# A change to a kernel

A Trainium2 kernel in raw Bass for eight cores. Each change is traced through the code before it is run; then its result is given, and at the end why.

## The inputs

From the reference program:

~~~python
D_MODEL = 1024
BATCH = 1
SEQ = 1024
DEPTH = 2
DEC_BATCH = 8
DEC_SEQ = 4
PAST_LEN = 2048
PAGE_SIZE = 128
D_MIX = D_MODEL
D_A = D_MIX // 2
HEAD_A = 64
N_HEADS_A = D_A // HEAD_A
LORA_W = 64
LORA_A = 64
LORA_G = 128
D_A_PROJ = 3 * D_A + LORA_W + LORA_A + LORA_G
SPLITS_A = (D_A, 2 * D_A, 3 * D_A, 3 * D_A + LORA_W, 3 * D_A + LORA_W + LORA_A)
D_B = D_MIX - D_A
S5_GROUP = 16
N_GROUPS_B = D_B // S5_GROUP
S5_STATE = 64
D_IN_AB = D_A_PROJ + D_B
HEAD_C = 128
HALF_C = HEAD_C // 2
N_HEADS_C = D_MIX // HEAD_C
SCALE_C = HALF_C ** -0.5
Q_BLOCK = 128
D_FF = 4 * D_MODEL
RMS_EPS = 1e-6
GN_EPS = 64e-5
DECAY_SCALE = math.exp(-0.5)
LAMBDA_INIT = 0.8 - 0.6 * math.exp(-0.3 * 1)
NEG_INF = -1e30
F32 = jnp.float32
kernel_name = 'hybrid_rwkv7_s5_diffattn_decoder_step'
~~~

The reference program's inputs, by name, type and shape, before any split over the cores:

~~~text
x_prompt: float32 [1, 1024, 1024]
x_sample: float32 [8, 4, 1024]
state_shift: float32 [8, 1792]
state_wkv: float32 [8, 8, 64, 64]
state_ssm_re: float32 [8, 32, 64]
state_ssm_im: float32 [8, 32, 64]
cache_k: float32 [160, 128, 8, 128]
cache_v: float32 [160, 128, 8, 128]
page_table: int32 [8, 16]
c_prompt: float32 [1, 1024]
c_sample: float32 [8, 1024]
norm_mix: float32 [2, 1024]
norm_mlp: float32 [2, 1024]
norm_f: float32 [1024]
w_ada: float32 [2, 1024, 6144]
b_ada: float32 [2, 6144]
w_out: float32 [2, 1024, 1024]
w_up: float32 [2, 1024, 4096]
w_down: float32 [2, 4096, 1024]
w_in_ab: float32 [1024, 2304]
rwkv_mu: float32 [1792]
rwkv_w0: float32 [512]
rwkv_w_up: float32 [64, 512]
rwkv_a0: float32 [512]
rwkv_a_up: float32 [64, 512]
rwkv_g_up: float32 [128, 512]
rwkv_k_k: float32 [512]
rwkv_k_a: float32 [512]
rwkv_r_k: float32 [8, 64]
rwkv_lnx_w: float32 [512]
rwkv_lnx_b: float32 [512]
s5_lam_re: float32 [32, 64]
s5_lam_im: float32 [32, 64]
s5_log_dt: float32 [32]
s5_b_re: float32 [32, 64, 16]
s5_b_im: float32 [32, 64, 16]
s5_c_re: float32 [32, 16, 64]
s5_c_im: float32 [32, 16, 64]
s5_d: float32 [32, 16]
s5_w_glu: float32 [512, 512]
s5_b_glu: float32 [512]
diff_w_qkv: float32 [1024, 3072]
diff_lq1: float32 [64]
diff_lk1: float32 [64]
diff_lq2: float32 [64]
diff_lk2: float32 [64]
diff_subln: float32 [128]
~~~

## The kernel

This version passes the check below. Parts that the changes do not touch are left out, as marked.

~~~python
import math
from contextlib import ExitStack
import numpy as np
import concourse.bass as bass
from concourse import mybir
F32 = mybir.dt.float32
I32 = mybir.dt.int32
F32R = mybir.dt.float32r
ALU = mybir.AluOpType
ACT = mybir.ActivationFunctionType
AX = mybir.AxisListType
P = 128
# ... lines 13 to 27 left out
C64 = 64
# ... lines 29 to 35 left out
EPS, GN_EPS = 1e-6, 64e-5
# ... lines 37 to 94 left out
    before = [i for i in range(n) if slot_of(i) == slot_of(n)]
# ... lines 96 to 123 left out
KIND = {step: kind for kind, steps in {
# ... lines 125 to 131 left out
    "post": "mean_sum centered qo_sq var_sum var_read gn_std qn_used gate_sum mix_tile",
# ... lines 133 to 163 left out
    def when(self, *step):
        if self.known is None:
            return self.sem("first_build"), 1
        name, value = self.known[step]
        return self.sem(name), value
# ... lines 169 to 196 left out
N_ALL = N_PAIR * N_TILE
N_POST = 6
# ... lines 199 to 201 left out
def slots():
    for s in range(-TILE_LAG, TILE_LAG * (N_ALL - 1) + N_STAGE + N_POST):
# ... lines 204 to 208 left out
        post = (g, t) if 0 <= g < N_ALL and t < N_POST else None
        step = s - SAMPLE_FIRST if 0 <= s - SAMPLE_FIRST < SAMPLE_STEPS else None
        yield s, old, new, prep, post, step
# ... lines 212 to 215 left out
        steps = [("z", j + 1, *divmod(i, KT)) for i in range(3 * len(CHUNKS) * KT)]
# ... lines 217 to 227 left out
    bank, before, last, u = {}, {}, {6: None, 7: None}, 0
# ... lines 229 to 249 left out
class Memory:
    def __init__(self, nc, ctx):
# ... lines 252 to 288 left out
        self.core = sb("core_sb", [P, 1 + CORES])
# ... lines 290 to 293 left out
        self.eps = sb("eps", [P, 4])
        self.banks = ctx.enter_context(nc.psum_tensor("banks", [P, 8, 512], F32))
# ... lines 296 to 311 left out
        self.S, self.S1 = r.take(C64), r.take(C64)
# ... lines 313 to 329 left out
        self.RN, self.KN, self.SQo, self.RV = (r.take(P) for _ in range(4))
# ... lines 331 to 444 left out
    sig, when = led.sig, led.when
# ... lines 446 to 475 left out
def gpsimd_program(nc, block, led, m, a, o):
    sig, when = led.sig, led.when
    @block.gpsimd
    def _(pool):
# ... lines 480 to 515 left out
        do(nc.gpsimd.memset(m.eps[:, 0:1], EPS))
        do(nc.gpsimd.memset(m.eps[:, 1:2], GN_EPS))
        do(nc.gpsimd.memset(m.eps[:, 2:3], LN_SCALE / 2), ("masks",))
# ... lines 519 to 586 left out
def tensor_program(nc, block, led, m):
    sig, when = led.sig, led.when
    banks = m.banks
    @block.tensor
    def _(pe):
# ... lines 592 to 758 left out
        for s, old, new, prep, post, step in slots():
# ... lines 760 to 762 left out
            tensor_rwkv_around(pe, led, m, mm, s % TILE_LAG, prep, post)
# ... lines 764 to 930 left out
    sig, when = led.sig, led.when
    j, _, cols = place(g)
    banks, p = m.banks, g % 2
# ... lines 934 to 939 left out
    def cell(bank, ch, i, n=1):
# ... lines 941 to 985 left out
    elif stage == S_F:
        pe.wait_ge(*when("d8_added", g))
        pe.wait_ge(*when("d8_copied", g))
        pe.wait_ge(*when("tm_ready", g))
        for h, u in enumerate(us):
            for ch, cs in enumerate(HALF):
                mm(cell(b, ch, 2 + h), PW[cs, 0, u, :], FF[cs, u, :])
            for ch, cs in enumerate(HALF):
                last = mm(cell(c, ch, h), m.G4[cs, p, h, A_KK, :], TM[cs, p, 2, HALF[h]])
        last.then_inc(*sig("pe", ("f4p", g)))
    elif stage in (S_L1, S_M1):
        lv = int(stage == S_M1)
        pe.wait_ge(*when("f_level", g, lv))
        if stage == S_L1 and g:
            pe.wait_ge(*when("o_read", g - 1, 0))
        for h, u in enumerate(us):
            for ch, cs in enumerate(HALF):
                mm(cell(a, ch, h), FF[cs, u, :], m.eye[cs, :])
            for ch, cs in enumerate(HALF):
                last = mm(cell(b, ch, h), m.G3[cs, p, h, 1 + lv, :], FF[cs, u, :])
        last.then_inc(*sig("pe", ("level_p1", g, lv)))
    elif stage in (S_L2, S_M2):
        lv = int(stage == S_M2)
        pe.wait_ge(*when("level_copied", g, lv))
        pe.wait_ge(*when("level_copied_t", g, lv))
        for h, u in enumerate(us):
            for ch, cs in enumerate(HALF):
                last = mm(cell(b, ch, 2 + h), FT[cs, u, :], PW[cs, 0, u, :])
        last.then_inc(*sig("pe", ("level_p2", g, lv)))
    elif stage == S_XY:
        pe.wait_ge(*when("f_level", g, 2))
        pe.wait_ge(*when("rhs_ready", g))
        for h, u in enumerate(us):
            for ch, cs in enumerate(HALF):
                last = mm(cell(c, ch, 2 * h, 2), FF[cs, u, :], m.RHS[cs, p, h, :, :])
        last.then_inc(*sig("pe", ("xy", g)))
    elif stage == S_ZQ:
        pe.wait_ge(*when("xy_copied", g))
        X, Y = XY[:, p, 0, :, :], XY[:, p, 1, :, :]
        def each(i, lhs, rhs, start=True, stop=True):
            for h, ch in units:
                cs = HALF[ch]
                ins = mm(cell((b, c)[ch], h, i), lhs(cs, h), rhs(cs, h), start, stop)
            return ins
        def gram(i):
            return lambda cs, h: m.G4[cs, p, h, i, :]
        def turned(i):
            return lambda cs, h: TM[cs, p, i, HALF[h]]
        each(0, lambda cs, h: X[cs, h, :], gram(A_RB))
        each(1, turned(2), gram(A_RK), True, False)
        each(1, lambda cs, h: Y[cs, h, :], gram(A_RB), False, True)
        each(2, lambda cs, h: X[cs, h, :], turned(1))
        each(3, turned(0), turned(2), True, False)
        each(3, turned(1), lambda cs, h: Y[cs, h, :], False, True).then_inc(*sig("pe", ("zq", g)))
    else:
        ch = stage - S_C0
        bank, k = (a, b)[ch], g % N_TILE
        if ch == 0:
            pe.wait_ge(*when("zt_ready", g))
            pe.wait_ge(*when("q_copied", g))
            if g + 1 < N_ALL:
                pe.wait_ge(*when("tm_ready", g + 1))
        pe.wait_ge(*when("state", j, 2 * k + ch))
        for hs in HALF:
            mm(banks[hs, bank, C64:P], m.QTD[hs, 2 * p + ch, 1, :], m.S[hs, :])
        for hs in HALF:
            last = mm(banks[hs, bank, 0:C64], m.S[hs, :], m.ZTt[hs, p, 64 * ch:64 * ch + 64])
        last.then_inc(*sig("pe", ("state_new", g, ch)))
def tensor_rwkv_around(pe, led, m, mm, i, prep, post):
    sig, when = led.sig, led.when
    around, g, q = m.banks[:, 5, :], prep and prep[0], post and post[0]
    def sums(at, lhs, rhs, step):
        mm(around[:, at * P:at * P + P], lhs, rhs).then_inc(*sig("pe", step))
    if i == 1:
        if post:
            pe.wait_ge(*when("qo_sq", q))
            sums(1, m.bd1[:, :], m.SQo, ("var_sum", q))
        if prep:
            if g:
                pe.wait_ge(*when("bon", g - 1))
            pe.wait_ge(*when("prep_sq", g))
            sums(0, m.bd1[:, :], m.SQ, ("kk_sum", g))
    elif i == 3:
        if post:
            pe.wait_ge(*when("var_read", q))
        if prep:
            pe.wait_ge(*when("kk_clamped", g))
            sums(2, m.bd1[:, :], m.RK, ("bonus_sum", g))
        if post:
            j, _, cols = place(q)
            sums(3, m.lorw[:, 1, j * P:j * P + P], m.sgd[:, cols], ("gate_sum", q))
    elif i == TILE_LAG - 1 and post:
        pe.wait_ge(*when("rw_free", q))
        sums(0, m.bd1[:, :], m.QO[:, q % 2, :], ("mean_sum", q))
def tensor_few(pe, led, m, mm, tr, step):
    sig, when = led.sig, led.when
    bank = m.banks[:, 7, :]
    rows = m.banks[0:N16, 7, :]
    halves = (slice(0, C64), slice(C64, P))
    A_KK, A_RK, D_T, A_RB = range(4)
    units = [(j, h, hs) for j in range(N_PAIR) for h, hs in enumerate(halves)]
    if step == 1:
        pe.wait_ge(*when(*unit_free(LAST_ON[7])))
        pe.wait_ge(*when("few_lc"))
        pe.wait_ge(*when("s0_in"))
        mm(bank[:, 0:N16], m.bd1[:, :], m.few_sq)
        mm(bank[:, N16:2 * N16], m.bd1[:, :], m.few_rk)
        for j in range(N_PAIR):
            last = tr(bank[:, 64 + j * C64:64 + j * C64 + C64], m.SOUT[:, 1, j * P:j * P + P])
        last.then_inc(*sig("pe", ("few_sums",)))
    elif step == 5:
        pe.wait_ge(*when("few_ready"))
        for i, src in enumerate((m.few_kb[:, 0, :], m.few_kb[:, 1, :], None, m.few_kr[:, 0, :])):
            last = tr(rows[:, i * P:i * P + P], m.few_v if src is None else src)
        last.then_inc(*sig("pe", ("few_turned",)))
    elif step == 7:
        pe.wait_ge(*when("few_copied"))
        for h in range(2):
            for i in range(2):
                mm(rows[:, h * 80 + 32 * i:h * 80 + 32 * i + 32].rearrange("p (i t) -> p i t", i=2), m.few_kah[:, h, i, :], m.few_kr)
            last = mm(rows[:, h * 80 + 64:h * 80 + 80], m.few_kr[:, 0, :], m.few_kah[:, h, 1, :])
        last.then_inc(*sig("pe", ("few_grams",)))
    elif step == 9:
        pe.wait_ge(*when("few_masked"))
        for h in range(2):
            mm(rows[:, h * N16:h * N16 + N16], m.fewG[:, h, D_T, :], m.fewG3[:, h, :])
            last = mm(rows[:, 64 + h * C64:64 + h * C64 + C64], m.fewG[:, h, A_KK, :], m.fewM[:, 2, halves[h]])
        last.then_inc(*sig("pe", ("few_d2",)))
    elif step == 11:
        pe.wait_ge(*when("few_d2_copied"))
        for h in range(2):
            last = mm(rows[:, h * N16:h * N16 + N16], m.few_pw[:, h, :], m.few_ff[:, h, :])
        last.then_inc(*sig("pe", ("few_d4",)))
    elif step == 13:
        pe.wait_ge(*when("few_f"))
        for h in range(2):
            last = mm(rows[:, h * P:h * P + P], m.few_ff[:, h, :], m.fewRHS[:, h, :, :])
        last.then_inc(*sig("pe", ("few_xy",)))
    elif step == 15:
        pe.wait_ge(*when("few_xy_copied"))
        zz, qq = (bank[:, 32 * i:32 * i + 32].rearrange("p (h t) -> p h t", h=2) for i in range(2))
        mm(zz, m.fewXY[:, 0, :, :], m.fewG[:, :, A_RB, :])
        mm(qq, m.fewM[:, 2, :], m.fewG[:, :, A_RK, :], True, False)
        mm(qq, m.fewXY[:, 1, :, :], m.fewG[:, :, A_RB, :], False, True)
        for j, h, hs in units:
            last = mm(bank[hs, 64 + j * C64:64 + j * C64 + C64], m.fewXY[:, 0, h, :], m.fewKB[:, 1, j, hs])
        last.then_inc(*sig("pe", ("few_zq",)))
    elif step == 17:
        pe.wait_ge(*when("few_zq_copied"))
        for j, h, hs in units:
            out = bank[hs, j * C64:j * C64 + C64]
            mm(out, m.fewKB[:, 0, j, hs], m.fewM[:, 2, hs], True, False)
            mm(out, m.fewKB[:, 1, j, hs], m.fewXY[:, 1, h, :], False, True)
        for j, h, hs in units:
            last = mm(bank[hs, 256 + j * TS:256 + j * TS + TS], m.few_s[hs, j, :], m.few_zt[hs, j * TS:j * TS + TS])
        last.then_inc(*sig("pe", ("few_du",)))
    elif step == 19:
        pe.wait_ge(*when("few_du_copied"))
        for j, h, hs in units:
            mm(bank[hs, j * C64:j * C64 + C64], m.few_tt[hs, j, :], m.few_s[hs, j, :])
        mm(bank[:, 256:256 + N16], m.bd1[:, :], m.few_qo).then_inc(*sig("pe", ("few_state",)))
    elif step == 21:
        pe.wait_ge(*when("few_square"))
        mm(bank[:, 0:N16], m.bd1[:, :], m.few_sq)
        for j in range(N_PAIR):
            last = mm(bank[:, N16 + j * TS:N16 + j * TS + TS], m.lorw[:, 1, j * P:j * P + P], m.sgd[:, TP:T])
        last.then_inc(*sig("pe", ("few_var",)))
    elif step == 24:
# ... lines 1154 to 1158 left out
    sig, when = led.sig, led.when
    banks = m.banks
# ... lines 1161 to 1251 left out
    sig, when = led.sig, led.when
    banks = m.banks
# ... lines 1254 to 1320 left out
def vector_program(nc, block, led, m):
    sig, when = led.sig, led.when
    banks, v = m.banks, nc.vector
    vec = m.vec
    @block.vector
    def _(ve):
# ... lines 1327 to 1332 left out
        def ts(out, x, s1, o1, s2=None, o2=None, steps=()):
            do(v.tensor_scalar(out, x, s1, None, o1) if o2 is None else v.tensor_scalar(out, x, s1, s2, o1, o2), *steps)
        def stt(out, x, s, y, o1, o2, *steps):
# ... lines 1336 to 1345 left out
        V_ = dict(ve=ve, do=do, tt=tt, ts=ts, stt=stt, cp=cp, red=red)
# ... lines 1347 to 1429 left out
        def z_mixed(n, c, bank, *steps):
# ... lines 1431 to 1433 left out
            def add(t, cnt, src, *done):
                stt(Z[:, t:t + cnt], src, mu, Z[:, t:t + cnt], ALU.mult, ALU.add, *done)
# ... lines 1436 to 1456 left out
        for s, old, new, prep, post, step in slots():
            for tile in (old, new):
                if tile:
                    vector_rwkv_stage(led, m, V_, *tile)
            if prep:
                vector_rwkv_prep(led, m, V_, *prep)
            if post:
                vector_rwkv_post(led, m, V_, *post)
            if step is not None:
                vector_few(led, m, V_, step)
            fill(late)
            late = PLAN.get(s, ())
        vector_s5(nc, led, m, V_)
# ... lines 1470 to 1482 left out
        def residual_tile(k, gate):
# ... lines 1484 to 1487 left out
            stt(two, banks[:, s:s + 2, 0:CH], gate[:, 0:1], two, ALU.mult, ALU.add)
            stt(x[:, 2 * CH:TP], banks[:, s + 2, 0:TAIL], gate[:, 0:1], x[:, 2 * CH:TP], ALU.mult, ALU.add)
            return n, x[:, TP:T], banks[:, s + 2, TAIL:TAIL + NS], gate[:, 1:2]
        def residual(n, x, ps, gate, *steps):
            stt(x, ps, gate, x, ALU.mult, ALU.add, ("set_free", n), *steps)
# ... lines 1493 to 1539 left out
        def own_rows(dst, block, n, *steps):
            ts(dst, block(0), m.core[:, 1:2], ALU.mult)
            for c in range(1, n):
                stt(dst, block(c), m.core[:, 1 + c:2 + c], dst, ALU.mult, ALU.add, *(steps if c == n - 1 else []))
# ... lines 1544 to 1564 left out
        for s in range(H_C + 1):
# ... lines 1566 to 1572 left out
            if s >= 1:
# ... lines 1574 to 1578 left out
                stt(P0, P1, st[:, 8:9], P0, ALU.mult, ALU.add, ("probs", s - 1))
        vector_sample_attention(nc, led, m, V_)
# ... lines 1581 to 1586 left out
        stt(m.oo, m.oo, m.st[:, 0, 0:1], m.ro, ALU.mult, ALU.mult, ("o_normed",))
# ... lines 1588 to 1619 left out
def masked_grams(m, tt, stt, p, full, single, g):
# ... lines 1621 to 1624 left out
    stt(F, m.G4[:, p, :, 2, :], -1.0, mid(m.eye, 2), ALU.mult, ALU.add, ("f_first", g))
def vector_rwkv_stage(led, m, V_, g, stage):
    ve, do, tt, ts, stt, cp = (V_[x] for x in ("ve", "do", "tt", "ts", "stt", "cp"))
    when, banks, p = led.when, m.banks, g % 2
    j, k, _ = place(g)
    a, b, c = 4, 2 * p, 2 * p + 1
    KR1, QO = m.KR[:, g % 3, 1, :], m.QO[:, p, :]
    us = slice(2 * p, 2 * p + 2)
    F, PW = m.FF[:, us, :], m.PW
    def cells(bank, first=0):
        return banks[:, bank, first * C64:first * C64 + P].rearrange("p (u t) -> p u t", t=C64)
    if stage == S_TM:
        ve.wait_ge(*when("grams", g))
        masked_grams(m, tt, stt, p, banks[:, b:c + 1, 0:256].rearrange("p h (i t) -> p h i t", t=C64),
                     banks[:, b:c + 1, 256:256 + C64], g)
    elif stage == S_D2:
        ve.wait_ge(*when("d2", g))
        cp(PW[:, 0, us, :], cells(b), ("d2_copied", g))
    elif stage == S_D4:
        ve.wait_ge(*when("d4", g))
        tt(F, F, cells(b, 2), ALU.add)
        cp(PW[:, 0, us, :], cells(b), ("d4_copied", g))
    elif stage == S_D8:
        ve.wait_ge(*when("d8", g))
        tt(F, F, cells(b, 2), ALU.add, ("d8_added", g))
    elif stage == S_F:
        ve.wait_ge(*when("f4p", g))
        tt(F, F, cells(b, 2), ALU.add, ("f_level", g, 0))
    elif stage in (S_L1, S_M1):
        lv = int(stage == S_M1)
        ve.wait_ge(*when("level_p1", g, lv))
        cp(PW[:, 0, us, :], cells(b), ("level_copied", g, lv))
    elif stage in (S_L2, S_M2):
        lv = int(stage == S_M2)
        ve.wait_ge(*when("level_p2", g, lv))
        tt(F, F, cells(b, 2), ALU.subtract, ("f_level", g, lv + 1))
    elif stage == S_ZQ:
        ve.wait_ge(*when("zq", g))
        tt(m.ZTt[:, p, 0:C64], KR1[:, 0:C64], banks[:, b, 0:C64], ALU.add, ("zt_first", g))
        ve.wait_ge(*when("q_first", g))
        tt(m.ZTt[:, p, C64:P], KR1[:, C64:P], banks[:, c, 0:C64], ALU.add, ("zt_ready", g))
    elif stage in (S_C0, S_C1):
        ch = stage - S_C0
        q, bank = 2 * k + ch, (a, b)[ch]
        Q, _, D = (m.QTD[:, 2 * p + ch, i, :] for i in range(3))
        if ch == 0:
            ve.wait_ge(*when("q_copied", g))
        stt(m.S1, m.S, m.E1[:, g % 3, ch, C64:C64 + 1], D, ALU.mult, ALU.add)
        ve.wait_ge(*when("state_new", g, ch))
        if q == 2 * N_TILE - 1:
            tt(m.SF[:, j, :], m.S1, banks[:, bank, C64:P], ALU.add)
            do(m.nc_vector.memset(m.S, 0.0), ("state", j + 1, 0))
        else:
            tt(m.S, m.S1, banks[:, bank, C64:P], ALU.add, ("state", j, q + 1))
        tt(QO[:, ch * C64:ch * C64 + C64], banks[:, bank, 0:C64], Q, ALU.add, ("o_read", g, ch), *([("rw_free", g)] if ch else []))
def vector_rwkv_prep(led, m, V_, g, r):
    ve, do, tt, ts, stt, cp = (V_[x] for x in ("ve", "do", "tt", "ts", "stt", "cp"))
    when, around, p, M = led.when, m.banks[:, 5, :], g % 2, ALU.mult
    j, k, cols = place(g)
    Zr, Zk, Zv = (m.Z[:, j % 2, i, cols] for i in range(3))
    KA, KB, KR, E1 = m.KA[:, p, :, :], m.KB[:, p, :, :], m.KR[:, g % 3, :, :], m.E1[:, g % 3, :, :]
    def chunks(ap):
        return ap.rearrange("p (c t) -> p c t", c=2)
    if r == 0:
        if k == 0:
            ve.wait_ge(*when("lw_ready", j))
        do(m.nc_vector.tensor_tensor_scan(m.Lc, m.rowm, m.LWA[:, 0, j, cols], 0.0, M, ALU.add), ("prep_lc", g))
    elif r == 1:
        ve.wait_ge(*when("prep_am", g))
        tt(KA[:, 0, :], m.Am, Zk, M)
        stt(m.RK, Zr, m.vec("rwkv_r_k", j), KA[:, 0, :], M, M, ("rk_ready", g))
    elif r == 2:
        ve.wait_ge(*when("kk_sum", g))
        ts(m.RN, around[:, 0:P], KK_MIN, ALU.max, steps=[("kk_clamped", g)])
        ve.wait_ge(*when("e_l", g))
        tt(chunks(KR[:, 1, :]), chunks(Zr), E1[:, :, 1:C64 + 1], M)
    elif r == 4:
        ve.wait_ge(*when("kk_norm", g))
        stt(m.KN, Zk, m.vec("rwkv_k_k", j), m.RN, M, M)
        tt(KA[:, 1, :], m.KN, m.LWA[:, 1, j, cols], M)
        tt(chunks(KR[:, 0, :]), chunks(m.KN), E1[:, :, 0:C64], M)
        ve.wait_ge(*when("bonus_sum", g))
        tt(m.BON[:, g % 4, :], around[:, 2 * P:3 * P], Zv, M, ("bon", g))
    elif r == 5:
        tt(KA, KA, mid(m.E2, 2), M)
        tt(KB.rearrange("p i (c t) -> p i c t", c=2), KA.rearrange("p i (c t) -> p i c t", c=2),
           E1[:, :, C64:C64 + 1].unsqueeze(1).to_broadcast([P, 2, 2, C64]), M, ("prep_done", g))
def vector_rwkv_post(led, m, V_, g, t):
    ve, tt, stt = (V_[x] for x in ("ve", "tt", "stt"))
    when, around, QO = led.when, m.banks[:, 5, :], m.QO[:, g % 2, :]
    j, _, cols = place(g)
    if t == 1:
        ve.wait_ge(*when("mean_sum", g))
        stt(QO, around[:, 0:P], -1.0 / C64, QO, ALU.mult, ALU.add, ("centered", g))
    elif t == 5:
        ve.wait_ge(*when("gn_std", g))
        tt(QO, QO, m.RV, ALU.mult, ("qn_used", g))
        stt(QO, QO, m.vec("rwkv_lnx_w", j), m.BON[:, g % 4, :], ALU.mult, ALU.add)
        ve.wait_ge(*when("gate_sum", g))
        stt(m.mT[:, j, cols], QO, m.vec("rwkv_lnx_b", j), around[:, 3 * P:4 * P], ALU.add, ALU.mult, ("mix_tile", g),
            *([("rwkv_done",)] if g == N_ALL - 1 else []))
def vector_few(led, m, V_, step):
    ve, do, tt, ts, stt, cp = (V_[x] for x in ("ve", "do", "tt", "ts", "stt", "cp"))
    when, M, A = led.when, ALU.mult, ALU.add
    bank, rows = m.banks[:, 7, :], m.banks[0:N16, 7, :]
    halves = (slice(0, C64), slice(C64, P))
    def z(i):
        return m.fewZ[:, :, i, :]
    def four(ap):
        return ap.rearrange("p (j t) -> p j t", j=N_PAIR)
    def per_pair(name):
        r = VEC[name][0]
        return rep(m.vecT[:, r:r + N_PAIR], TS)
    LW, LA = m.LWA[:, 0, :, TP:T], m.LWA[:, 1, :, TP:T]
    E1 = m.few_e1
    if step == 0:
        cp(four(m.few_e2), LW)
        do(m.nc_vector.tensor_tensor_scan(m.few_lc, m.few_row, m.few_e2, 0.0, M, A))
        tt(four(m.few_kn), z(1), per_pair("rwkv_k_k"), M)
        tt(m.few_sq, m.few_kn, m.few_kn, M)
        ts(four(m.few_rn), LA, -1.0, A)
        tt(four(m.few_rn), four(m.few_rn), per_pair("rwkv_k_a"), M)
        stt(four(m.few_ka[:, 0, :]), four(m.few_rn), 1.0, z(1), A, M)
        tt(four(m.few_rk), z(0), four(m.few_ka[:, 0, :]), M)
        tt(four(m.few_rk), four(m.few_rk), per_pair("rwkv_r_k"), M)
        cp(four(m.few_v), z(2), ("few_lc",))
    elif step == 2:
        ve.wait_ge(*when("few_sums"))
        ts(m.few_rn, bank[:, 0:N16], KK_MIN, ALU.max, steps=[("few_clamped",)])
        tt(m.few_bon, bank[:, N16:2 * N16], m.few_v, M)
        cp(m.few_s, bank[:, 64:64 + N_PAIR * C64].rearrange("p (j v) -> p j v", j=N_PAIR))
    elif step == 4:
        ve.wait_ge(*when("few_norm"))
        tt(m.few_kn, m.few_kn, m.few_rn, M)
        tt(four(m.few_kr[:, 0, :]), four(m.few_kn), E1[:, :, 0:TS], M)
        tt(four(m.few_kr[:, 1, :]), z(0), E1[:, :, 1:TS + 1], M)
        tt(four(m.few_ka[:, 1, :]), four(m.few_kn), LA, M)
        tt(m.few_ka, m.few_ka, mid(m.few_e2, 2), M)
        wc = E1[:, :, TS:TS + 1].unsqueeze(1).to_broadcast([P, 2, N_PAIR, TS])
        tt(m.few_kb.rearrange("p i (j t) -> p i j t", j=N_PAIR), m.few_ka.rearrange("p i (j t) -> p i j t", j=N_PAIR), wc, M)
        for h in range(2):
            ts(m.few_kah[:, h, :, :], m.few_ka, m.half[:, h:h + 1], M, steps=[("few_ready",)] if h else ())
    elif step == 6:
        ve.wait_ge(*when("few_turned"))
        cp(m.fewM, rows.rearrange("p (i c) -> p i c", i=4), ("few_copied",))
        cp(m.fewRHS[:, :, 0, :], m.fewM[:, 3, :].rearrange("p (h v) -> p h v", h=2))
        rows_of = m.few_rows.unsqueeze(2).to_broadcast([N16, N_PAIR, P])
        for i in range(2):
            tt(m.fewKB[:, i, :, :], mid(m.fewM[:, i, :], N_PAIR), rows_of, M)
    elif step == 8:
        ve.wait_ge(*when("few_grams"))
        full = rows[:, 0:160].rearrange("p (h x) -> p h x", h=2)
        tt(m.fewG, full[:, :, 0:64].rearrange("p h (i t) -> p h i t", i=4),
           m.msk4[:, 0:4, :].unsqueeze(1).to_broadcast([N16, 2, 4, N16]), M)
        tt(m.fewG3, full[:, :, 64:80], mid(m.msk4[:, 4, :], 2), M)
        stt(m.few_ff, m.fewG[:, :, 2, :], -1.0, mid(m.ident[0:N16, 0:N16], 2), M, A, ("few_masked",))
    elif step == 10:
        ve.wait_ge(*when("few_d2"))
        cp(m.few_pw, rows[:, 0:2 * N16].rearrange("p (h t) -> p h t", h=2))
        cp(m.fewRHS[:, :, 1, :], rows[:, 64:64 + P].rearrange("p (h v) -> p h v", h=2), ("few_d2_copied",))
    elif step == 12:
        ve.wait_ge(*when("few_d4"))
        tt(m.few_ff, m.few_ff, rows[:, 0:2 * N16].rearrange("p (h t) -> p h t", h=2), A, ("few_f",))
    elif step == 14:
        ve.wait_ge(*when("few_xy"))
        ts(m.fewXY, rows[:, 0:256].rearrange("p (h i v) -> p i h v", h=2, i=2), -1.0, M, steps=[("few_xy_copied",)])
    elif step == 16:
        ve.wait_ge(*when("few_zq"))
        for h, hs in enumerate(halves):
            tt(m.few_zt[hs, :], m.few_kr[hs, 1, :], bank[hs, h * N16:h * N16 + N16], A)
            cp(m.few_qt[hs, :], bank[hs, 32 + h * N16:32 + h * N16 + N16])
        cp(m.few_tt, bank[:, 64:64 + N_PAIR * C64].rearrange("p (j v) -> p j v", j=N_PAIR), ("few_zq_copied",))
    elif step == 18:
        tt(m.few_s1, m.few_s, E1[:, :, TS:TS + 1].to_broadcast([P, N_PAIR, C64]), M)
        ve.wait_ge(*when("few_du"))
        tt(m.few_s1, m.few_s1, bank[:, 0:N_PAIR * C64].rearrange("p (j v) -> p j v", j=N_PAIR), A)
        tt(m.few_qo, bank[:, 256:256 + N16], m.few_qt, A, ("few_du_copied",))
    elif step == 20:
        ve.wait_ge(*when("few_state"))
        tt(m.few_s1, m.few_s1, bank[:, 0:N_PAIR * C64].rearrange("p (j v) -> p j v", j=N_PAIR), A)
        stt(m.few_qo, bank[:, 256:256 + N16], -1.0 / C64, m.few_qo, M, A)
# ... lines 1806 to 1816 left out
def vector_s5(nc, led, m, V_):
    when = led.when
    ve, do, tt, ts, stt, cp = (V_[x] for x in ("ve", "do", "tt", "ts", "stt", "cp"))
    banks, v = m.banks, nc.vector
    A, S, M = ALU.add, ALU.subtract, ALU.mult
# ... lines 1822 to 1837 left out
    stt(TH, W2, -TWO_PI_HI, TH, M, A)
    stt(TH, W2, -TWO_PI_LO, TH, M, A)
# ... lines 1840 to 1897 left out
    for R, I in ((m.EC, m.ES), (m.FC, m.FS)):
# ... lines 1899 to 1958 left out
    for q in range(4):
# ... lines 1960 to 1963 left out
        for gg in range(8):
            g = 8 * q + gg
            stt(m.Tm[:, gg, :], m.ident[:, :], DC[:, g:g + 1], banks[:, 4 + gg // 4, (gg % 4) * P:(gg % 4) * P + P], M, A,
# ... lines 1967 to 1996 left out
def vector_sample_attention(nc, led, m, V_):
    when = led.when
    ve, do, tt, ts, stt, cp, red = (V_[x] for x in ("ve", "do", "tt", "ts", "stt", "cp", "red"))
    banks, v, ident = m.banks, nc.vector, m.ident
# ... lines 2001 to 2065 left out
def scalar_program(nc, block, led, m, a):
    sig, when = led.sig, led.when
    banks, vec = m.banks, m.vec
    @block.scalar
    def _(ac):
# ... lines 2071 to 2074 left out
        def act(out, x, f, *steps, bias=0.0, scale=1.0, accum=None):
            kw = {"accum_out": accum} if accum is not None else {}
            do(nc.scalar.activation(out, x, f, bias=bias, scale=scale, **kw), *steps)
# ... lines 2078 to 2109 left out
        def bias_rows(n, bank):
            layer, s = n // 24, (n % 24) * 2
            for h in range(2):
                act(m.modT[:, layer, s + h, :], banks[:, bank, 256 + h * 16:256 + h * 16 + ND], ACT.Identity,
                    *([("mod_biased", n)] if h else []), bias=m.bT[:, layer * 48 + s + h:layer * 48 + s + h + 1])
# ... lines 2115 to 2124 left out
        def roots(dst, step, **kw):
            n, s = next_set()
            act(m.eps[:, 3:4], m.eps[:, 0:1], ACT.Ln)
            ac.wait_ge(*when("set_done", n))
            for c, (t0, t1) in enumerate(CHUNKS):
                act(dst[:, t0:t1], banks[:, s + c, 0:t1 - t0], ACT.Ln, *([("set_free", n)] if c == 2 else []), **kw)
            act(dst, dst, ACT.Exp, step, scale=-0.5)
        def squares(layer, w, between=None):
# ... lines 2133 to 2139 left out
            if (layer, w) != (0, 0):
                roots(m.rstd, ("std", (layer, w)), bias=m.eps[:, 0:1])
        squares(0, 0)
        modulation(0, ADA_FIRST)
        roots(m.rstd, ("std", (0, 0)), bias=m.eps[:, 0:1])
        ac.wait_ge(*when("gain", 0, 0))
        for k in range(KT):
            ac.wait_ge(*when("h_scaled", 0, 0, k))
            h, G, sh = m.hT[:, k, :], m.gain[:, 0, 0, k, :], m.modT[:, 0, SH_M + k, :]
            for i, cols in enumerate((slice(0, TP), slice(TP, T))):
                act(h[:, cols], h[:, cols], ACT.Identity,
                    *([("h_ready", 0, 0, k)] + ([("h_ready", 0, 0)] if k == KT - 1 else []) if i else []),
                    bias=sh[:, i:i + 1], scale=G[:, i:i + 1])
        def z_scaled(n, c, bank):
# ... lines 2154 to 2160 left out
            act(Z[:, t0:t1], banks[:, bank, 0:t1 - t0], ACT.Copy, ("z_scaled", n, c), scale=m.keep[:, zi:zi + 1])
# ... lines 2162 to 2189 left out
        def decay_row(j, i):
# ... lines 2191 to 2194 left out
            for c, (t0, t1) in enumerate(CHUNKS):
                act(m.LWA[:, i, j, t0:t1], banks[:, s + c, 0:t1 - t0], ACT.Sigmoid,
                    *([("set_free", n), *([("lw_ready", j)] if i else [])] if c == 2 else []),
                    bias=vec(("rwkv_w0", "rwkv_a0")[i], j))
# ... lines 2199 to 2212 left out
        for s, old, new, prep, post, step in slots():
# ... lines 2214 to 2218 left out
            if post:
                scalar_rwkv_post(ac, led, m, act, *post)
            if s % TILE_LAG == 3:
                scalar_rwkv_roots(ac, led, m, act, prep[0] if prep else None, post[0] if post else None)
# ... lines 2223 to 2230 left out
        for i, (bank, cnt) in enumerate(((0, 512), (1, 512), (2, 512), (3, 256))):
            cp(m.shout[:, i * 512:i * 512 + cnt], banks[0:ND, bank, 0:cnt], *([("shout_ready",)] if i == 3 else []))
        c = m.c
        def crow(k):
# ... lines 2235 to 2243 left out
            act(dst[64:128], src[64:128], ACT.Copy, ("crow_copied", k), scale=sign)
        for i in range(U_UNITS):
# ... lines 2246 to 2257 left out
            if i == 9:
                ac.wait_ge(*when("angles"))
                act(c["MAG8"], c["W1"], ACT.Exp, scale=float(L8))
# ... lines 2261 to 2332 left out
        for ft in range(4):
# ... lines 2334 to 2337 left out
            for c, (t0, t1) in enumerate(CHUNKS):
                act(m.sT[:, t0:t1], banks[:, s + c, 0:t1 - t0], ACT.Sigmoid, *([("glu_sig", ft), ("set_free", n)] if c == 2 else []),
                    bias=vec("s5_b_glu", ft))
# ... lines 2341 to 2343 left out
        def split_norm(layer, w):
            for k in range(KT):
                ac.wait_ge(*when("h_scaled", layer, w, k))
                u, G, sh = m.sq[:, k % 2, :], m.gain[:, layer, w, k, :], m.modT[:, layer, (SH_M, SH_F)[w] + k, :]
                for i, cols in enumerate((slice(0, TP), slice(TP, T))):
                    act(u[:, cols], u[:, cols], ACT.Identity, bias=sh[:, i:i + 1], scale=G[:, i:i + 1])
# ... lines 2350 to 2398 left out
        for i in range(4):
            ac.wait_ge(*when("own_done", i))
            act(m.qo[:, 2 * i:2 * i + 2, :], banks[:, i % 4, 0:2 * TO].rearrange("p (h t) -> p h t", h=2), ACT.Copy,
                ("own_free", i), *([("q_own",)] if i == 3 else []), scale=0.125)
# ... lines 2403 to 2406 left out
        for s in range(H_C + 2):
            for c in range(2):
# ... lines 2409 to 2414 left out
                if s < H_C:
# ... lines 2416 to 2418 left out
                    act(m.Pp[:, s % 3, c, :], row, ACT.Exp, ("scores_free", s, c), bias=st[:, 2 + c:3 + c],
                        accum=st[:, 4 + c:5 + c])
                if s >= 2 and c == 1:
                    ac.wait_ge(*when("o_done", h))
                    cp(m.oo[:, h, 0:OWN], banks[:, 6 + s % 2, 0:P], ("o_copied", h))
        scalar_sample_attention(nc, ac, led, m, act, cp)
        ac.wait_ge(*when("oT_done"))
        act(m.sqo, m.oo, ACT.Square, ("o_sq",))
        ac.wait_ge(*when("o_summed"))
        ro = m.ro.rearrange("p k t -> p (k t)").rearrange("p (c t) -> p c t", c=3)
        act(ro, banks[:, 4:7, 0:KT * TO // 3], ACT.Ln, scale=float(D // P), bias=m.eps[:, 0:1])
        act(ro, ro, ACT.Exp, ("o_std",), scale=-0.5)
        def own_std(step):
            ac.wait_ge(*when("own_x", step))
            act(m.sqo, m.xo, ACT.Square, ("own_squares", step))
            ac.wait_ge(*when("own_summed", step))
            act(m.ro[:, 0, :], banks[:, 4, 0:TO], ACT.Ln, bias=m.eps[:, 0:1])
            act(m.ro[:, 0, :], m.ro[:, 0, :], ACT.Exp, ("own_std", step), scale=-0.5)
        own_std("mlp")
        i = 8
        for q in range(4):
            for k in range(4):
                ac.wait_ge(*when("own_done", i))
                act(m.mo[:, 2 * k:2 * k + 2, :], banks[:, i % 4, 0:2 * TO].rearrange("p (h t) -> p h t", h=2), ACT.Relu,
                    ("own_free", i), ("own_relu", i))
                i += 1
            i += 4
        own_std("final")
        ac.wait_ge(*when("y_turned_rows"))
        cp(m.yout[:, 0, :], banks[:, 0:2, :].rearrange("p b c -> p (b c)"))
        cp(m.yout[0:NS, 1, :], banks[0:NS, 2:4, :].rearrange("p b c -> p (b c)"), ("y_rows",))
def scalar_rwkv_stage(ac, led, m, act, cp, g, stage):
    when, banks, p = led.when, m.banks, g % 2
    a, b, c = 4, 2 * p, 2 * p + 1
    us = slice(2 * p, 2 * p + 2)
    def cells(bank):
        return banks[:, bank, 0:P].rearrange("p (u t) -> p u t", t=C64)
    if stage == S_D2:
        ac.wait_ge(*when("d2", g))
        cp(m.PW[:, 1, us, :], cells(c), ("d2_copied_t", g))
        ac.wait_ge(*when("tm_turned", g))
        cp(m.TM[:, p, :, :], banks[:, a, :].rearrange("p (i f) -> p i f", i=4), ("tm_ready", g))
    elif stage == S_D4:
        ac.wait_ge(*when("d4", g))
        cp(m.PW[:, 1, us, :], cells(c), ("d4_copied_t", g))
    elif stage == S_D8:
        ac.wait_ge(*when("d8", g))
        cp(m.PW[:, 0, us, :], cells(c), ("d8_copied", g))
    elif stage == S_F:
        ac.wait_ge(*when("f4p", g))
        cp(m.RHS[:, p, :, 1, :], banks[:, c, 0:2 * C64].rearrange("p (h v) -> p h v", h=2))
        cp(m.RHS[:, p, :, 0, :], m.TM[:, p, 3, :].rearrange("p (h v) -> p h v", h=2), ("rhs_ready", g))
    elif stage in (S_L1, S_M1):
        lv = int(stage == S_M1)
        ac.wait_ge(*when("level_p1", g, lv))
        cp(m.FT[:, us, :], cells(a), ("level_copied_t", g, lv))
    elif stage == S_XY:
        ac.wait_ge(*when("xy", g))
        act(m.XY[:, p, :, :, :], banks[:, c, 0:256].rearrange("p (h i v) -> p i h v", h=2, i=2), ACT.Copy, ("xy_copied", g), scale=-1.0)
    elif stage == S_ZQ:
        ac.wait_ge(*when("zq", g))
        cp(m.QTD[:, 2 * p + 1, :, :], banks[:, c, C64:256].rearrange("p (i t) -> p i t", t=C64), ("q_first", g))
        ac.wait_ge(*when("zt_first", g))
        cp(m.QTD[:, 2 * p, :, :], banks[:, b, C64:256].rearrange("p (i t) -> p i t", t=C64), ("q_copied", g))
def scalar_rwkv_prep(ac, led, m, act, g, r):
    when = led.when
    j, k, cols = place(g)
    if r == 0:
        if g:
            ac.wait_ge(*when("prep_done", g - 1))
        c = (k * P + P - 1) // CH
        ac.wait_ge(*(when("z_copied", j, 3 + c) if j else when("z_ready", z_number(0, 1))))
        act(m.SQ, m.Z[:, j % 2, 1, cols], ACT.Square, ("prep_sq", g), scale=m.vec("rwkv_k_k", j))
        act(m.Am, m.LWA[:, 1, j, cols], ACT.Identity, ("prep_am", g), scale=m.vec("rwkv_k_a", j), bias=m.kac[:, j:j + 1])
    elif r == 1:
        ac.wait_ge(*when("prep_lc", g))
        if g >= 3:
            ac.wait_ge(*when("rw_free", g - 3))
        act(m.E1[:, g % 3, :, 1:C64 + 1], m.Lc.rearrange("p (c t) -> p c t", c=2), ACT.Exp, scale=-DECAY)
        act(m.E2, m.Lc, ACT.Exp, ("e_l", g), scale=DECAY)
def scalar_rwkv_post(ac, led, m, act, g, t):
    when = led.when
    if t == 1:
        ac.wait_ge(*when("centered", g))
        act(m.SQo, m.QO[:, g % 2, :], ACT.Square, ("qo_sq", g))
def scalar_rwkv_roots(ac, led, m, act, prep, post):
    when = led.when
    if prep is not None:
        ac.wait_ge(*when("kk_clamped", prep))
        act(m.RN, m.RN, ACT.Ln, scale=KK_SCALE)
    if post is not None:
        if post:
            ac.wait_ge(*when("qn_used", post - 1))
        ac.wait_ge(*when("var_sum", post))
        act(m.RV, m.banks[:, 5, P:2 * P], ACT.Ln, ("var_read", post), scale=1.0 / C64, bias=m.eps[:, 1:2])
    if prep is not None:
        act(m.RN, m.RN, ACT.Exp, ("kk_norm", prep), scale=-0.5, bias=m.eps[:, 2:3])
    if post is not None:
        act(m.RV, m.RV, ACT.Exp, ("gn_std", post), scale=-0.5)
def scalar_few(ac, led, m, act, step):
    when, bank = led.when, m.banks[:, 7, :]
    lc = m.few_lc.rearrange("p (j t) -> p j t", j=N_PAIR)
    if step == 1:
        ac.wait_ge(*when("few_lc"))
        act(m.few_e1[:, :, 1:TS + 1], lc, ACT.Exp, scale=-DECAY)
        act(m.few_e2, m.few_lc, ACT.Exp, ("few_exp",), scale=DECAY)
    elif step == 3:
        ac.wait_ge(*when("few_clamped"))
        act(m.few_rn, m.few_rn, ACT.Ln, scale=KK_SCALE)
        act(m.few_rn, m.few_rn, ACT.Exp, ("few_norm",), scale=-0.5, bias=m.eps[:, 2:3])
    elif step == 22:
        ac.wait_ge(*when("few_var"))
        act(m.few_rv, bank[:, 0:N16], ACT.Ln, scale=1.0 / C64, bias=m.eps[:, 1:2])
        act(m.few_rv, m.few_rv, ACT.Exp, ("few_std",), scale=-0.5)
def scalar_sample_attention(nc, ac, led, m, act, cp):
    when = led.when
    banks = m.banks
    for b in range(NB):
        for p in range(N_PAGES):
            e = b * N_PAGES + p
            ac.wait_ge(*when("page_turned", e, 0))
            if e >= 2:
                ac.wait_ge(*when("page_scored", e - 2))
            cp(m.KTp[:, p % 2, 0:4, :], banks[:, 4, :].rearrange("p (h k) -> p h k", h=4), ("page_copied", e, 0))
        ac.wait_ge(*when("s_max", b))
        ss = m.ss
        if b:
            ac.wait_ge(*when("pts_done", b - 1))
        act(m.Ps[:, 0:2048], banks[:, 0:4, :].rearrange("p b k -> p (b k)"), ACT.Exp, bias=ss[:, 3:4],
            accum=ss[:, 4:5])
        act(m.Ps[:, 2048:2048 + NS], m.Sn[:, 0:NS], ACT.Exp, ("s_exp", b), bias=ss[:, 3:4], accum=ss[:, 5:6])
_OUTS = [("y_prompt", (1, OWN, D)), ("y_sample", (NB, TS, D)), ("p_shift", (1, 1792)), ("p_wkv", (1, 8, 64, 64)),
         ("p_ssm_re", (1, 32, 64)), ("p_ssm_im", (1, 32, 64)), ("p_k", (1, OWN, H_C, P)), ("p_v", (1, OWN, H_C, P)),
         ("s_shift", (NB, 1792)), ("s_wkv", (NB, 8, 64, 64)), ("s_ssm_re", (NB, 32, 64)), ("s_ssm_im", (NB, 32, 64)),
         ("s_k", (NB, TS, H_C, P)), ("s_v", (NB, TS, H_C, P))]
_BY_ROWS = ("y_prompt", "p_k", "p_v")
_BY_SAMPLE = ("x_sample", "state_shift", "state_wkv", "state_ssm_re", "state_ssm_im", "page_table", "c_sample")
def kernel(**inputs):
    import concourse.bacc as bacc
    from concourse.bass_utils import run_bass_kernel_spmd as run
    shared = {f"in_{k}": np.ascontiguousarray(v) for k, v in inputs.items() if k not in _BY_SAMPLE}
    maps = []
    for c in range(CORES):
        number = np.array([c * OWN] + [float(i == c) for i in range(CORES)], dtype=np.float32)
        maps.append({**shared, **{f"in_{k}": np.ascontiguousarray(inputs[k][c:c + 1]) for k in _BY_SAMPLE}, "in_core": number})
    def build(known):
        nc = bacc.Bacc("TRN2", target_bir_lowering=False, num_devices=CORES)
        a = {k[3:]: nc.dram_tensor(k, v.shape, mybir.dt.from_np(v.dtype), kind="ExternalInput").ap()
             for k, v in maps[0].items()}
        o = {n: nc.dram_tensor(f"out_{n}", s, F32, kind="ExternalOutput").ap() for n, s in _OUTS}
        return nc, decoder_step(nc, a, o, known)
    _, known = build(None)
    nc, _ = build(known)
    r = run(nc, maps, core_ids=list(range(CORES))).results
    def joined(n):
        if n in _BY_ROWS:
            return np.concatenate([r[c][f"out_{n}"] for c in range(CORES)], axis=1)
        if n.startswith("p_"):
            return r[0][f"out_{n}"]
        return np.concatenate([r[c][f"out_{n}"] for c in range(CORES)], axis=0)
    return tuple(joined(n) for n, _ in _OUTS)
~~~

## The check

Each version is built for the chip and then run in the instruction-level simulator with its race detector on. The run must end, and the outputs must be finite and agree with the reference within bounds. A version can fail by a data race, a semaphore race, a deadlock, NaN or inf, wrong values, a read of memory that it has not written, or a refusal by the build. The simulator fills memory that was never written with NaN and refuses most reads of bytes that still belong to an earlier tile.

## Change 1, to the kernel above

~~~diff
--- before.py
+++ after.py
@@ -1710,12 +1710,15 @@
         tt(KB.rearrange("p i (c t) -> p i c t", c=2), KA.rearrange("p i (c t) -> p i c t", c=2),
            E1[:, :, C64:C64 + 1].unsqueeze(1).to_broadcast([P, 2, 2, C64]), M, ("prep_done", g))
 def vector_rwkv_post(led, m, V_, g, t):
-    ve, tt, stt = (V_[x] for x in ("ve", "tt", "stt"))
+    ve, tt, ts, stt = (V_[x] for x in ("ve", "tt", "ts", "stt"))
     when, around, QO = led.when, m.banks[:, 5, :], m.QO[:, g % 2, :]
     j, _, cols = place(g)
     if t == 1:
         ve.wait_ge(*when("mean_sum", g))
         stt(QO, around[:, 0:P], -1.0 / C64, QO, ALU.mult, ALU.add, ("centered", g))
+    elif t == 3:
+        ve.wait_ge(*when("var_sum", g))
+        ts(m.RV, around[:, P:2 * P], 1.0 / C64, ALU.mult, GN_EPS, ALU.add, steps=[("var_read", g)])
     elif t == 5:
         ve.wait_ge(*when("gn_std", g))
         tt(QO, QO, m.RV, ALU.mult, ("qn_used", g))
@@ -2500,6 +2503,8 @@
     when = led.when
     if t == 1:
         ac.wait_ge(*when("centered", g))
+        if g:
+            ac.wait_ge(*when("var_sum", g - 1))
         act(m.SQo, m.QO[:, g % 2, :], ACT.Square, ("qo_sq", g))
 def scalar_rwkv_roots(ac, led, m, act, prep, post):
     when = led.when
@@ -2507,10 +2512,8 @@
         ac.wait_ge(*when("kk_clamped", prep))
         act(m.RN, m.RN, ACT.Ln, scale=KK_SCALE)
     if post is not None:
-        if post:
-            ac.wait_ge(*when("qn_used", post - 1))
-        ac.wait_ge(*when("var_sum", post))
-        act(m.RV, m.banks[:, 5, P:2 * P], ACT.Ln, ("var_read", post), scale=1.0 / C64, bias=m.eps[:, 1:2])
+        ac.wait_ge(*when("var_read", post))
+        act(m.RV, m.RV, ACT.Ln)
     if prep is not None:
         act(m.RN, m.RN, ACT.Exp, ("kk_norm", prep), scale=-0.5, bias=m.eps[:, 2:3])
     if post is not None:
~~~

### Trace

1. The diff, hunk by hunk.
 - `vector_rwkv_post` also unpacks `ts` from `V_`.
 - A new branch `t == 3` on the vector engine waits `var_sum`, reads bank 5 columns P:2P, writes `m.RV` and signals `var_read`.
 - `scalar_rwkv_post` at `t == 1` gains a wait on `("var_sum", g - 1)` before writing `m.SQo`.
 - `scalar_rwkv_roots` loses the waits on `qn_used` and `var_sum`. It waits `var_read` instead, and its Ln works on `m.RV` in place, with no scale or bias. The signal of `var_read` leaves the scalar engine.

2. Legality and arguments. `ts(out, x, s1, o1, s2=None, o2=None, steps=())` receives `1.0 / C64, ALU.mult, GN_EPS, ALU.add, steps=[...]`, so it computes x/64 + 64e-5. The old Ln applied the same scale, and its bias came from `m.eps[:, 1:2]`, which the pool fills with `GN_EPS`. `V_` holds `ts`, and `GN_EPS` is a module constant. The input is one PSUM tensor and the output is fp32 SBUF; the Trainium skill's PSUM page lets VectorE read PSUM with at most one tensor input from there. The plain `act(m.RV, m.RV, ACT.Ln)` uses the default bias 0.0, as other Ln and Exp calls do. The value into Exp with scale -0.5 is unchanged: Ln(var/64 + eps).

3. Slot timing. The formula for `post` is left out, but printed lines constrain it. The printed stages are S_TM, S_D2, S_D4, S_D8, S_F, S_L1, S_L2, S_M1, S_M2, S_XY, S_ZQ, S_C0 and S_C1, which is 13. `mean_sum` is issued at i = TILE_LAG-1, and the loop ends at `TILE_LAG * (N_ALL - 1) + N_STAGE + N_POST`. With N_STAGE = 13 and TILE_LAG = 7, post of tile g starts at s = 7g+13, so i = 6 at t = 0. That matches `mean_sum`. Then t = 1 is i = 0, t = 2 is i = 1 (`var_sum`), t = 3 is i = 2, t = 4 is i = 3 (roots, gate) and t = 5 is i = 4. The loop starts at -TILE_LAG, so prep r agrees with i: `kk_sum` at i = 1 and clamping at r = 2.

4. Does the new bank 5 read collide with a matmul? At i = 1 the tensor engine issues `var_sum` into columns P:2P and then, if prep exists, `kk_sum` into columns 0:P of the same bank. A reader released by `var_sum` alone could overlap `kk_sum`. In slot i = 2 the vector program calls prep before post, and prep r = 2 begins `ve.wait_ge(*when("kk_sum", g))`. Hence the read comes after both matmuls. In the last tiles there is no prep and also no `kk_sum`.

5. What writes bank 5 next? At i = 3 the tensor engine executes `pe.wait_ge(*when("var_read", q))` before `bonus_sum` and `gate_sum`. `var_read` is now signalled by the vector read itself. The scalar engine no longer reads bank 5 in this path, so nothing is left unguarded by moving the signal. `mean_sum` of the next tile at i = 6 waits `rw_free`, signalled by the vector engine in S_C1 at s = 7q+19, after this read.

6. `m.RV` across tiles. First tile: the vector engine writes RV at s = 16, scalar Ln and Exp follow at s = 17, vector reads at s = 18. Middle tile g: the write at 7g+16 follows the read of tile g-1 at 7g+11 on the same engine, where the vector program's `do` waits for each instruction's own signal. Tile g-1's scalar Exp is ordered by the vector wait on `gn_std` at t = 5. The scalar Ln then waits `var_read`, which comes after that write, so removing the `qn_used` wait leaves the overwrite ordered. `m.RN` has the same pattern: read at r = 4, rewritten at the next r = 2, and passed on through `kk_clamped`. Last tile: the same, and `gn_std` is still awaited.

7. `m.SQo`. The matmul `var_sum(g-1)` reads SQo, and scalar writes it for g at t = 1. The lost `var_sum` wait in roots used to cover this. The added `ac.wait_ge(*when("var_sum", g - 1))` covers it directly, and for g = 0 there is no earlier reader.

8. Could the new waits close a cycle? Vector in slot 2 waits `var_sum` from tensor slot 1, which waits `qo_sq` from scalar slot 0, which waits `centered` from vector slot 0. With prep present, vector already waits there for `kk_sum`, issued after `var_sum`. Scalar roots in slot 3 waits for vector slot 2, as it already does through `kk_clamped`. The added scalar wait concerns a matmul of seven slots earlier. Every edge goes to an earlier slot, or to an earlier point of the same one. In tail slots without prep, the tensor slot 1 stages again need only vector work up to slot 1.

9. Semaphore naming. Could moving `var_read` to another engine mix two incrementers? The kind "post" already holds tensor steps (`mean_sum`), vector steps (`centered`, `qn_used`) and scalar steps (`qo_sq`, `gn_std`), and `sig` takes an engine name in `sig("pe", ...)`. The ledger body is left out. The steps of that kind already come from three engines, and a second build takes the values of the first, so the vector's count simply gains one increment per tile. `qn_used` keeps its signal without this waiter; here that increment disturbs no wait.

10. Weighing. No fault stands. The riskiest new access is the vector read of bank 5 beside `kk_sum`, closed by the `kk_sum` wait in prep r = 2, which precedes post in the same slot. The remaining uncertainty is the left-out slot formula and ledger. The forecast is that the version passes.

Verdict before the run: it passes the check (chance of passing: 88 in 100).

### Result

The version passed the check.

## Why change 1 passed

A near version failed with a data race:

~~~text
PsumBankConflict: PSUM bank conflict (core 0): Activation READ(banks) and the earlier PE WRITE(banks) both use PSUM bank 5, partitions 0-31, and nothing orders them: the earlier instruction is PE instruction #625 and engine Activation is only synchronized with PE instructions through #623.
Prior Instruction I-1437 :  PE Matmult out=[dt.float32@banks_set+2944:[[4096, 128], [1, 128]]] in=[dt.float32@work_set+8220:[[16432, 128], [1, 128]], dt.float32@work_set+512:[[16432, 128], [1, 128]]] start_tensor_calc=True stop_tensor_calc=True tile_size=(128, 128) tile_position=(0, 0)  update:S[pe_post]++1
[cut]
~~~

From that version to this one:

~~~diff
--- before.py
+++ after.py
@@ -1067,6 +1067,6 @@
             sums(0, m.bd1[:, :], m.SQ, ("kk_sum", g))
     elif i == 3:
-        if post and q:
-            pe.wait_ge(*when("mix_tile", q - 1))
+        if post:
+            pe.wait_ge(*when("var_read", q))
         if prep:
             pe.wait_ge(*when("kk_clamped", g))
@@ -1711,5 +1711,5 @@
            E1[:, :, C64:C64 + 1].unsqueeze(1).to_broadcast([P, 2, 2, C64]), M, ("prep_done", g))
 def vector_rwkv_post(led, m, V_, g, t):
-    ve, tt, stt = (V_[x] for x in ("ve", "tt", "stt"))
+    ve, tt, ts, stt = (V_[x] for x in ("ve", "tt", "ts", "stt"))
     when, around, QO = led.when, m.banks[:, 5, :], m.QO[:, g % 2, :]
     j, _, cols = place(g)
@@ -1717,4 +1717,7 @@
         ve.wait_ge(*when("mean_sum", g))
         stt(QO, around[:, 0:P], -1.0 / C64, QO, ALU.mult, ALU.add, ("centered", g))
+    elif t == 3:
+        ve.wait_ge(*when("var_sum", g))
+        ts(m.RV, around[:, P:2 * P], 1.0 / C64, ALU.mult, GN_EPS, ALU.add, steps=[("var_read", g)])
     elif t == 5:
         ve.wait_ge(*when("gn_std", g))
@@ -2501,4 +2504,6 @@
     if t == 1:
         ac.wait_ge(*when("centered", g))
+        if g:
+            ac.wait_ge(*when("var_sum", g - 1))
         act(m.SQo, m.QO[:, g % 2, :], ACT.Square, ("qo_sq", g))
 def scalar_rwkv_roots(ac, led, m, act, prep, post):
@@ -2508,8 +2513,6 @@
         act(m.RN, m.RN, ACT.Ln, scale=KK_SCALE)
     if post is not None:
-        if post:
-            ac.wait_ge(*when("qn_used", post - 1))
-        ac.wait_ge(*when("var_sum", post))
-        act(m.RV, m.banks[:, 5, P:2 * P], ACT.Ln, ("var_read", post), scale=1.0 / C64, bias=m.eps[:, 1:2])
+        ac.wait_ge(*when("var_read", post))
+        act(m.RV, m.RV, ACT.Ln)
     if prep is not None:
         act(m.RN, m.RN, ACT.Exp, ("kk_norm", prep), scale=-0.5, bias=m.eps[:, 2:3])
~~~

It could most easily have broken at bank 5. PE writes `bonus_sum` and `gate_sum` there at `i == 3`, while a reader of `var_sum`'s columns P:2P may still be active. The columns differ, but the conflict is per bank: the PSUM page says two engines on one bank and quadrant collide even on disjoint columns, and the message's conflict line states the clash by bank and partitions.

`pe.wait_ge(*when("var_read", q))` closes it. PE passes it only after the read that signals `var_read`, now the vector `ts(m.RV, around[:, P:2 * P], ...)`. The earlier `kk_sum` is ordered before that read by `ve.wait_ge(*when("kk_sum", g))` in prep, which runs before post in the slot.

The near version waited for `("mix_tile", q - 1)` at `i == 3`, and its scalar Ln read bank 5 after waits (`kk_clamped`, `qn_used` of the tile before, `var_sum`) none of which orders it against `gate_sum`. The PE write in the message starts at 2944 = 5·512 + 384, column 3P, which is `gate_sum`, and it updates `pe_post`. PE #625 lay beyond #623, the last one Activation was synchronized with, so Ln and `gate_sum` were unordered. The kernel before change 1 has the same scalar read and was protected by the same `var_read` wait.

On a chip. No chip run of this version is shown, and a pass in the simulator leaves that open.

The trace in hindsight. The forecast was right, and step 5 decided it: the `var_read` wait before the `i == 3` matmuls is the line the near version lacked. Step 4 closed the other bank 5 neighbour, `kk_sum`, provided that prep r = 2 and post t = 3 share a slot, as step 3 inferred.

Step 8 is false where it says "a matmul of seven slots earlier". By step 3's own numbers `var_sum` of g-1 runs at 7(g-1)+15 = 7g+8 and the new wait stands at 7g+14, six slots later; the conclusion survives.

Step 3 inferred TILE_LAG = 7, N_STAGE = 13 and the post formula from left-out lines, and step 8's tail claim rests on left-out stage code. The pass shows no deadlock or race in the run. For step 9, `pe_post` in the message fits counters kept per engine and kind.

To carry over. When the read of a PSUM bank moves to another engine, check that the completion signal moves with it and that the next matmul into any columns of that bank still waits for it, and that matmuls issued just before are ordered too.
